# A change to a kernel

A Trainium2 kernel in raw Bass. Each change is traced through the code before it is run; then its result is given, and at the end why.

## The inputs

From the reference program:

~~~python
D_MODEL = 1024
BATCH = 1
SEQ = 256
DEPTH = 1
CHUNK = 64
D_CONV = D_MODEL
CONV_WIDTH = 31
D_SGU = D_MODEL
SGU_BLOCK = 128
SGU_GROUPS = 8
SGU_GROUP_DIM = D_SGU // SGU_GROUPS
D_IN = 2 * D_CONV + 2 * D_SGU + 2 * D_MODEL
SPLITS = (D_CONV, 2 * D_CONV, 2 * D_CONV + 2 * D_SGU, 2 * D_CONV + 2 * D_SGU + D_MODEL)
N_EXPERTS = 32
TOP_K = 4
D_EXPERT = D_MODEL
SWIGLU_LIMIT = 7.0
SWIGLU_ALPHA = 1.702
MOE_BLOCK = 128
LN_EPS = 1e-5
DEEPNORM_ALPHA = float((2 * DEPTH) ** 0.25)
DEEPNORM_BETA = float((8 * DEPTH) ** -0.25)
DEPTH_2 = 2
N_MIXERS = 2
N_POOL_LAYERS = (DEPTH_2 + 1) // 2
N_GDN_LAYERS = DEPTH_2 // 2
PLE_DIM = 256
D_FF = 4 * D_MODEL
POOL_WINDOWS = (2, 4, 8, 16)
N_POOL_GROUPS = len(POOL_WINDOWS)
POOL_GROUP = D_MODEL // N_POOL_GROUPS
GDN_HEADS = 8
GDN_HEAD_DIM = 128
GDN_KEY_DIM = GDN_HEADS * GDN_HEAD_DIM
GDN_VAL_DIM = GDN_HEADS * GDN_HEAD_DIM
GDN_CONV_DIM = 2 * GDN_KEY_DIM + GDN_VAL_DIM
CONV_WIDTH_2 = 4
RMS_EPS = 1e-6
L2_EPS = 1e-6
def setup_inputs(seed=0):
    out = dict(first_inputs(seed))
    for name, value in second_inputs(seed + 1).items():
        if name != "x":
            out[name + "_2"] = value
    return out
def setup_inputs(seed=0):
    import zlib
    import numpy as np
    out = dict(_drawn_inputs(seed))
    spreads = {}
    factors = {'b_mod': 4.473,
     'b_in': 8.0,
     'conv_b': 8.0,
     'ln_a_g': 8.0,
     'ln_a_b': 33.121,
     'b_a': 23.851,
     'ln_v_g': 8.0,
     'ln_v_b': 38.342,
     'b_s': 7.676,
     'b_b': 25.721,
     'b_out': 8.0,
     'b_router': 22.125,
     'b_gu': 8.0,
     'b_dn': 8.0,
     'post2_b': 3.048,
     'pool_b_2': 4.198,
     'gdn_norm_w_2': 25.824,
     'ple_gate_b_2': 8.0}
    for name, (base, spread) in spreads.items():
        noise = np.random.default_rng([zlib.crc32(name.encode()), seed]).standard_normal(out[name].shape)
        drawn = base * np.exp(spread * noise) if base else spread * noise
        out[name] = __import__('jax').numpy.asarray(drawn.astype(out[name].dtype))
    for name, factor in factors.items():
        out[name] = (out[name] * factor).astype(out[name].dtype)
    return out
~~~

## The kernel

This version passes the check below. Parts that the changes do not touch are left out, as marked.

~~~python
from contextlib import ExitStack
import concourse.bass as bass
from concourse import mybir
F32 = mybir.dt.float32
F32R = mybir.dt.float32r
BF16 = mybir.dt.bfloat16
I32 = mybir.dt.int32
ALU = mybir.AluOpType
ACT = mybir.ActivationFunctionType
AX = mybir.AxisListType
P = 128
BANKS = 8
BANK = 512
# ... lines 14 to 17 left out
KCH = 64
# ... lines 19 to 29 left out
def build(nc, A, out):
    S, D = A["x"].shape[1], A["x"].shape[2]
    NT = S // P
    ND = D // P
    NH = D // BANK
    TAPS = A["conv_w"].shape[1]
    PADC = TAPS - 1
    NE = A["w_router"].shape[2]
# ... lines 38 to 44 left out
    HEADS = A["gdn_a_log_2"].shape[1]
# ... lines 46 to 50 left out
    with ctx:
        def sb(name, shape, dt=F32):
            return ctx.enter_context(nc.sbuf_tensor(name, shape, dt))
        def sem(name):
            return ctx.enter_context(nc.semaphore(name))
# ... lines 56 to 64 left out
        g2_bc = sb("g2_bc", [P, D])
        cols = sb("cols", [P, BANK])
        ident = sb("ident", [P, P])
        ones = sb("ones", [P, P])
        minus_half = sb("minus_half", [P, 8])
        before = sb("before", [P, P])
        upto = sb("upto", [P, P])
        chunk_ones = sb("chunk_ones", [P, P])
        decay_mask = sb("decay_mask", [P, P])
# ... lines 74 to 105 left out
        def tok(i):
            return a(i).rearrange("p (t d) -> p t d", d=D)
        def half(i, j):
            return area[:, i * 2048 + j * 1024:i * 2048 + (j + 1) * 1024].rearrange("p (h d) -> p h d", d=P)
        def feat_r(i):
            return area_r[:, i * 2048:(i + 1) * 2048].rearrange("p (m t) -> p m t", t=S)
        def tok_r(i):
            return area_r[:, i * 2048:(i + 1) * 2048].rearrange("p (t d) -> p t d", d=D)
# ... lines 114 to 217 left out
        LATE = {name: n - PRE for name, n in first_unit.items() if n >= PRE}
# ... lines 219 to 229 left out
        def split_unit(eng, i, part):
            raw = ring[:, i % RING2, :, :]
            if part == "high":
                eng.wait_ge(w_full[i % RING2], landed_count(PRE + i))
                eng.wait_ge(w_used, PRE + NU * NE + max(i - SPLITS + 1, 0))
                nc.scalar.activation(unit_high(i), raw, ACT.Copy).then_inc(w_high, 1)
            else:
                eng.wait_ge(w_high, i + 1)
                nc.vector.tensor_tensor(unit_low(i), raw, unit_high(i), ALU.subtract).then_inc(w_split, 1)
        def split_early(eng, i, part):
            n = split_unit_of[i]
            raw = ring[:, slot_of(n), :, :]
            if part == "high":
# ... lines 243 to 245 left out
                nc.scalar.activation(unit_high(i), raw, ACT.Copy).then_inc(early_high, 1)
            else:
                eng.wait_ge(early_high, i + 1)
                nc.vector.tensor_tensor(unit_low(i), raw, unit_high(i), ALU.subtract).then_inc(early_split, 1)
        class EarlySplitter:
            def __init__(self, eng, part):
                self.eng, self.part, self.next = eng, part, 0
            def below(self, end):
                for i in range(self.next, end):
                    split_early(self.eng, i, self.part)
                self.next = max(self.next, end)
        class Splitter:
            def __init__(self, eng, part):
                self.eng, self.part, self.next = eng, part, 0
            def below(self, end):
                for i in range(self.next, min(end, len(stream) - PRE)):
                    split_unit(self.eng, i, self.part)
                self.next = max(self.next, end)
        first_group, total = {}, [0]
        def group(name, n, align=None):
            while align is not None and total[0] % BANKS != align:
                total[0] += 1
            first_group[name] = total[0]
            total[0] += n
# ... lines 270 to 276 left out
        group("pool_tok", 4)
        for i in range(2):
            if i == 1:
                group("x4T", 4)
                for s in range(6):
                    group(f"qkv{s}", 2)
                    if s:
                        group(f"qkvT{s - 1}", 2)
# ... lines 285 to 303 stand in the diff
                        if 2 * n + c > 0:
                            group(f"wS.{n}.{c}", 2)
# ... lines 306 to 314 stand in the diff
            group(f"gate_{i}", 4)
            group(f"proj_{i}", 4)
            group(f"w1_{i}", 2 * DFF // BANK)
            group(f"w2_{i}", 4)
        def G(name, i=0):
            return first_group[name] + i
        def bank(g):
            return banks[g % BANKS]
        used, at = {}, [0] * BANKS
# ... lines 324 to 341 left out
        def full(eng, g):
            eng.wait_ge(bank_full[g % BANKS], used[g])
        def emptied(eng, g):
            eng.wait_ge(bank_free[g % BANKS], used[g])
        def fills(ins, g):
            ins.then_inc(bank_full[g % BANKS], 1)
        def empties(ins, g):
            ins.then_inc(bank_free[g % BANKS], 1)
# ... lines 350 to 354 left out
        x_high = sem("x_high")
        alpha_done = sem("alpha_done")
        hid_high = sem("hid_high")
        root_asked, root_given = sem("root_asked"), sem("root_given")
# ... lines 359 to 369 left out
        dve_step = sem("dve_step")
# ... lines 371 to 389 left out
        cpad_ready = sem("cpad_ready")
        silu_ready = sem("silu_ready")
        conv4_ready = sem("conv4_ready")
# ... lines 393 to 398 stand in the diff
        for name, n in (("c", ND), ("b_mod", 48), ("b_in", 48), ("conv_b", ND), ("ln_a_g", ND), ("ln_a_b", ND),
                        ("b_a", ND), ("b_b", ND), ("b_out", ND),
                        ("gdn_conv", 3 * ND * GTAPS), ("conv_w", TAPS * ND)):
# ... lines 402 to 407 left out
        ws_raw, wsT = half(9, 0), half(9, 1)
# ... lines 409 to 412 left out
        def rows(v):
            return v.rearrange("(r n) -> r n", n=P)
# ... lines 415 to 433 stand in the diff
        h2_tok = tok(2)
        gate_diag = apad[:, :, :].rearrange("p m t -> p (m t)")[:, 0:2 * D].rearrange("p (h d) -> p h d", d=P)
# ... lines 436 to 457 left out
        s_ = {n: sm[:, i, :, :] for i, n in enumerate(
# ... lines 459 to 484 left out
        def experts(eng, steps, overflow, last_block):
            head = {eng.engine: 0} if steps is PE else None
            with nc.Fori(0, NE // EG, engines=[eng.engine], head_slot=head) as g:
                for j in range(EG):
                    n_tok = eng.value_load(counts[0:1, bass.ds(g * EG + j, 1)], min_val=0, max_val=S)
                    with eng.Fori(1, NBLK) as b:
                        with eng.If(n_tok - b * BLK > 0):
                            overflow((g, j, b))
                        with eng.Else():
                            steps.started(eng, (g, j, b))
                            eng.sem_inc(steps.sem, steps.over_len)
# ... lines 496 to 544 left out
        def _(pool):
            n = [0]
            def link(ins):
                n[0] += 1
                ins.then_inc(pool_step, 1)
                pool.wait_ge(pool_step, n[0])
# ... lines 551 to 559 left out
            def inverse_root(t):
                roots[0] += 1
                pool.wait_ge(root_asked, roots[0])
                nc.gpsimd.tensor_tensor(t, t, minus_half[:, 0:t.shape[1]], ALU.pow).then_inc(root_given, 1)
# ... lines 564 to 676 left out
        def _(pe):
# ... lines 678 to 1145 left out
            def z_half(s, h):
# ... lines 1147 to 1174 left out
            kk, qq = tok(3), tok(2)
            ev = [0]
            def dve_step_ready():
                ev[0] += 1
                pe.wait_ge(gdn_dve, ev[0])
            def heads(name, fn, qs=(0, 1), at=0, ready=None):
# ... lines 1181 to 1189 left out
            def product(l, r):
                return lambda bk, i, h: mm(bk[:, i * P:(i + 1) * P], l[:, h, :], r[:, h, :], start=True, stop=True)
            def tr(src):
                return lambda bk, i, h: mm(bk[:, i * P:(i + 1) * P], src(h), ident[:, :], is_transpose=True,
                                           start=True, stop=True)
# ... lines 1195 to 1202 stand in the diff
                ins = mm(bank(g)[:, HEADS:2 * HEADS], chunk_ones[:, :], s_["gl"][:, n, :], start=True, stop=True)
# ... lines 1204 to 1247 stand in the diff
                    r = slice(c * KCH, (c + 1) * KCH)
                    first = 2 * n + c == 0
# ... lines 1250 to 1274 stand in the diff
        def _(act):
            f = nc.scalar.activation
            n = [0]
            def link(ins):
                n[0] += 1
                ins.then_inc(act_step, 1)
                act.wait_ge(act_step, n[0])
            def load(dst, src, s):
                act.dma_start(dst, src).then_inc(s, 16)
# ... lines 1284 to 1409 left out
            late = Splitter(act, "high")
# ... lines 1411 to 1422 left out
            def ffn(i):
                w0 = LATE[f"gate{i}"]
# ... lines 1425 to 1435 left out
                w0 = LATE[f"w1_{i}"]
# ... lines 1437 to 1464 left out
            w0 = LATE["qkv"]
# ... lines 1466 to 1479 left out
            def silu_z(s):
                for t in range(NT):
                    g = G(f"z{s}", t)
                    full(act, g)
                    empties(f(tok(5)[:, t, s * BANK:(s + 1) * BANK], bank(g)[:, :], ACT.Silu), g)
            silu_z(0)
            late.below(w0 + 17)
            act.wait_ge(gdn_act, 1)
# ... lines 1488 to 1490 left out
            f(s_["sp"], s_["abs"], ACT.Ln, bias=1.0).then_inc(gdn_act, 1)
            ev = [2]
            def dve_gave():
                ev[0] += 1
                act.wait_ge(gdn_act, ev[0])
            def copy_heads(name, dst):
                for q in range(2):
                    g = G(name, q)
                    full(act, g)
                    empties(f(dst[:, 4 * q:4 * q + 4, :],
                              bank(g)[:, :].rearrange("p (h d) -> p h d", d=P), ACT.Copy), g)
            def decay_columns(n_):
                dve_gave()
# ... lines 1504 to 1534 stand in the diff
                    first = 2 * n_ + c == 0
                    for q in range(2):
                        g = G(f"o.{n_}.{c}" if first else f"wS.{n_}.{c}", q)
# ... lines 1538 to 1552 stand in the diff
        def _(dve):
            v = nc.vector
            n = [0]
            def link(ins):
                n[0] += 1
                ins.then_inc(dve_step, 1)
                dve.wait_ge(dve_step, n[0])
            roots = [0]
            def inverse_root():
                roots[0] += 1
                dve.sem_inc(root_asked, 1)
                dve.wait_ge(root_given, roots[0])
            def piece_stats(src, t, hf):
                link(v.bn_stats(stats[:, t, hf, :], src[:, t, hf * BANK:(hf + 1) * BANK]))
            def moments():
                for t in range(NT):
                    n[0] += 1
                    v.bn_aggr(mv[:, t, :], stats[:, t, :, :].rearrange("p a b -> p (a b)")).then_inc(dve_step, 1)
                dve.wait_ge(dve_step, n[0])
                link(v.tensor_scalar(rstd[:, :], mv[:, :, 1], EPS, None, ALU.add))
                dve.sem_inc(root_asked, 1)
            def root_there():
                roots[0] += 1
                dve.wait_ge(root_given, roots[0])
# ... lines 1577 to 1580 left out
            def normalise(dst, src, ready):
                moments()
                root_there()
                for t in range(NT):
                    v.tensor_scalar(dst[:, t, :], src[:, t, :], mv[:, t, 0:1], rstd[:, t:t + 1],
                                    ALU.subtract, ALU.mult).then_inc(ready, 1)
            norm = [0]
            def layer_norm(x, ready=None, after=lambda t: None):
# ... lines 1589 to 1591 left out
                for t in range(NT):
                    n[0] += 1
                    v.scalar_tensor_tensor(x[:, t, :], x[:, t, :], mv[:, t, 0:1], gain_bc[:, :],
                                           ALU.subtract, ALU.mult).then_inc(dve_step, 1)
                dve.wait_ge(dve_step, n[0])
# ... lines 1597 to 1604 left out
            def tick(s, k=1):
                dve.sem_inc(s, k)
# ... lines 1607 to 1720 left out
            def bias_thirds(r, hf):
                ps, cs = slice(NE * r, NE * (r + 1)), slice(hf * 1024, (hf + 1) * 1024)
# ... lines 1723 to 1757 left out
            def low_part(g, dst, high):
                highs[0] += 1
                dve.wait_ge(x_high, highs[0])
                full(dve, g)
                empties(v.tensor_tensor(dst, bank(g)[:, :].rearrange("p (m t) -> p m t", m=dst.shape[1])
                                        if len(dst.shape) == 3 else bank(g)[:, :], high, ALU.subtract), g)
# ... lines 1764 to 1922 left out
            for t in range(NT):
                for hf in range(NH):
                    g = G("moe", 2 * t + hf)
                    full(dve, g)
                    cs = slice(hf * BANK, (hf + 1) * BANK)
# ... lines 1928 to 1941 left out
            def ffn(i):
                w0 = LATE[f"gate{i}"]
# ... lines 1944 to 1947 left out
                for s in range(NH):
                    for t in range(NT):
# ... lines 1950 to 1952 left out
                        cs = slice(s * BANK, (s + 1) * BANK)
# ... lines 1954 to 1957 left out
                w0 = LATE[f"w1_{i}"]
# ... lines 1959 to 1976 left out
            w0 = LATE["qkv"]
# ... lines 1978 to 1981 left out
            def qkv_tokens(s):
                for t in range(NT):
                    g = G(f"qkvT{s}", t)
                    full(dve, g)
                    dst = tok(2 + s // 2)[:, t, (s % 2) * BANK:(s % 2 + 1) * BANK]
                    empties(v.tensor_copy(dst, bank(g)[:, :]), g)
            for s in range(6):
# ... lines 1989 to 1993 left out
                for j in range(GTAPS):
                    for m in range(4):
                        w = col("gdn_conv", j * 3 * ND + 4 * s + m)
                        src, dst = cp[:, s % 2, m, j:j + S], sl[s % 2][:, m, :]
# ... lines 1998 to 2009 left out
            qq, kk, vv, zz = tok(2), tok(3), tok(4), tok(5)
            def by_head(x, n_):
                return x[:, n_, :].rearrange("p (h d) -> p h d", d=P)
            def spread_head(c):
                return c.unsqueeze(2).to_broadcast([P, HEADS, P])
            def squares(x, ss, n_):
                x, ss = by_head(x, n_), s_[ss][:, n_, :]
                link(v.tensor_tensor(per_head, x, x, ALU.mult))
                link(v.tensor_reduce(ss, per_head, AX.X, ALU.add))
                link(v.tensor_scalar(ss, ss, 1e-6, None, ALU.add))
                dve.sem_inc(root_asked, 1)
            def unit_length(x, ss, n_, scale):
                x, ss = by_head(x, n_), s_[ss][:, n_, :]
                root_there()
                if scale != 1.0:
                    link(v.tensor_scalar(ss, ss, scale, None, ALU.mult))
                link(v.tensor_tensor(x, x, spread_head(ss), ALU.mult))
# ... lines 2027 to 2043 left out
            dve.wait_ge(gdn_act, 2)
            link(v.scalar_tensor_tensor(s_["sp"], s_["al"], 0.0, s_["sp"], ALU.max, ALU.add))
            link(v.scalar_tensor_tensor(s_["gl"], s_["sp"], -1.0,
                                        s_["ea"][:, 0, :].unsqueeze(1).to_broadcast([P, NT, HEADS]),
                                        ALU.mult, ALU.mult))
            ev = [2]
            def z_weighed(n_):
                z = by_head(zz, n_)
                link(v.tensor_tensor(z, z, normw_bc[:, :].unsqueeze(1).to_broadcast([P, HEADS, P]), ALU.mult))
            def decay_columns(n_):
                g = G(f"g_col.{n_}")
                full(dve, g)
                link(v.tensor_copy(s_["g"][:, n_, :], bank(g)[:, 0:HEADS]))
                empties(v.tensor_tensor(s_["kd"][:, n_, :], bank(g)[:, HEADS:2 * HEADS], s_["g"][:, n_, :],
                                        ALU.subtract), g)
                emptied(dve, g)
                tick(gdn_act)
                ev[0] += 1
            def add_o(n_, c):
                if 2 * n_ + c == 0:
                    return
                r = slice(c * KCH, (c + 1) * KCH)
                for q in range(2):
# ... lines 2067 to 2146 stand in the diff
                            full(dve, g)
                            d4 = dst[:, 4 * q:4 * q + 4, :]
                            empties(v.tensor_tensor(d4, d4, bank(g)[:, :].rearrange("p (h d) -> p h d", d=P),
# ... lines 2150 to 2212 stand in the diff
def kernel(**inputs):
    import numpy as np
    import concourse.bacc as bacc
# ... lines 2216 to 2218 left out
    for name, value in inputs.items():
        array = np.ascontiguousarray(value)
        arrays[f"in_{name}"] = array
        A[name] = nc.dram_tensor(f"in_{name}", array.shape, mybir.dt.from_np(array.dtype), kind="ExternalInput").ap()
# ... lines 2223 to 2226 left out
~~~

## The check

Each version is built for the chip and then run in the instruction-level simulator with its race detector on. The run must end, and the outputs must be finite and agree with the reference within bounds. A version can fail by a data race, a semaphore race, a deadlock, NaN or inf, wrong values, a read of memory that it has not written, or a refusal by the build. The simulator fills memory that was never written with NaN and refuses most reads of bytes that still belong to an earlier tile.

## Change 1, to the kernel above

~~~diff
--- before.py
+++ after.py
@@ -285,19 +285,25 @@
                 group("z0", 2)
                 group("ba", 1)
                 group("qkvT5", 2)
-                def ahead(n):
-                    for name, k in (("g_col", 1), ("g_row", 2), ("kT", 2), ("qT", 2)):
-                        group(f"{name}.{n}", k)
-                ahead(0)
+                def ahead(n, *names):
+                    for name, k in (("g_col", 1), ("g_row", 2), ("kT", 2), ("qT", 2), ("kbT", 2), ("AT", 2),
+                                    ("qkT", 2), ("oT", 2)):
+                        if name in names:
+                            group(f"{name}.{n}", k)
+                ahead(0, "g_col", "g_row", "kT", "qT")
+                ahead(0, "kbT")
+                group("z1", 2)
+                ahead(0, "AT", "qkT")
+                beside = {2: ("g_col", "g_row", "kT"), 3: ("qT", "kbT"), 4: ("AT",), 5: ("qkT",)}
                 for n in range(NT):
-                    for name, k in (("kbT", 2), ("z1", 2), ("AT", 2), ("qkT", 2), ("X1", 2)):
-                        if name != "z1":
-                            group(f"{name}.{n}", k)
-                        elif n == 0:
-                            group("z1", 2)
+                    group(f"X1.{n}", 2)
                     for s in range(1, 6):
                         group(f"T{s}.{n}", 2)
                         group(f"XX{s}.{n}", 4 if s < 5 else 2)
+                        if n == 0 and s in beside:
+                            ahead(1, *beside[s])
+                        if n == 1 and s == 4:
+                            ahead(0, "oT")
                     group(f"u.{n}", 2)
                     group(f"wT.{n}", 2)
                     for c in range(2):
@@ -306,9 +312,7 @@
                         if 2 * n + c < 3:
                             group(f"S.{n}.{c}", 2)
                         group(f"o.{n}.{c}", 2)
-                    if n == 0:
-                        ahead(1)
-                    group(f"oT.{n}", 2)
+                ahead(1, "oT")
                 group("gdn_out", 4)
             group(f"xT_{i}", 4)
             group(f"pT_{i}", 1)
@@ -393,6 +397,7 @@
         gdn_dve = sem("gdn_dve")
         gdn_act = sem("gdn_act")
         u_ready = sem("u_ready")
+        next_ready, g_row_exp = sem("next_ready"), sem("g_row_exp")
         pe_mark = sem("pe_mark")
         out_done = sem("out_done")
         COL, c0 = {}, 0
@@ -415,19 +420,20 @@
         window = apad[:, :, :].rearrange("p m t -> p (m t)")[:, 0:len(WINDOWS) * 3 * P]\
             .rearrange("p (g b t) -> p g b t", g=len(WINDOWS), b=3)
         pool_scale_bc, pool_b_row = a(7)[:, 0:D], a(7)[0:1, D:2 * D]
-        H = {}
-        for name, (i, j) in dict(kT=(6, 0), kbT=(6, 1), qT=(7, 0), DT=(7, 1), AT=(8, 0),
-                                 X=(8, 1), T=(9, 1), state=(10, 0), g_row=(10, 1)).items():
-            H[name] = half(i, j)
         pads = apad[:, :, :].rearrange("p m t -> p (m t)")[:, 0:2 * D].rearrange("p (j h d) -> p j h d", j=2, d=P)
-        H["qkT"], H["kbg"] = pads[:, 0, :, :], pads[:, 1, :, :]
-        inverse_T = (half(10, 0), half(9, 0))
-        per_head = g2_bc[:, :].rearrange("p (h d) -> p h d", d=P)
         state_pair = a(6).rearrange("p (h c d) -> p h c d", c=2, d=P)
         pair_parts = a(6).rearrange("p (h c j d) -> p j h c d", c=2, j=2, d=KCH)
+        qd_T, w_T = pair_parts[:, 0], pair_parts[:, 1]
         QS, WS = slice(0, KCH), slice(KCH, P)
-        H["kb"], H["qdT"], H["wT"], H["M"], H["u"], H["o"] = \
-            H["qkT"], pair_parts[:, 0], pair_parts[:, 1], H["DT"], H["T"], H["DT"]
+        per_head = g2_bc[:, :].rearrange("p (h d) -> p h d", d=P)
+        old_q = [tok(2)[:, t, :].rearrange("p (h d) -> p h d", d=P) for t in range(NT)]
+        X, T, state, o_tok = half(8, 1), half(9, 1), half(10, 0), half(7, 1)
+        u_tok = T
+        H = [dict(kb=pads[:, 0], kbg=pads[:, 1], kT=half(6, 0), kbT=half(6, 1), qT=half(7, 0), DT=half(7, 1),
+                  AT=half(8, 0), qkT=pads[:, 0], M=half(7, 1), XT=half(10, 0), g_row=half(10, 1),
+                  squares=pads[:, 0]),
+             dict(kb=half(1, 1), kbg=half(1, 1), kT=old_q[0], kbT=half(9, 0), qT=half(7, 0), DT=w_T,
+                  AT=half(9, 0), qkT=old_q[0], M=old_q[1], XT=half(8, 0), g_row=half(1, 0), squares=X)]
         def by_chunk(t):
             return t.rearrange("p h (c d) -> p h c d", c=2)
         w3, w6, w7 = a(3), a(6), a(7)
@@ -1195,8 +1201,7 @@
             def both_emptied(name):
                 for q in range(2):
                     emptied(pe, G(name, q))
-            def rows_and_transposes(n):
-                dve_step_ready()
+            def decay_products(n):
                 g = G(f"g_col.{n}")
                 claim(pe, g)
                 mm(bank(g)[:, 0:HEADS], upto[:, :], s_["gl"][:, n, :], start=True, stop=True)
@@ -1204,44 +1209,47 @@
                 fills(ins, g)
                 heads(f"g_row.{n}", lambda bk, i, h: mm(bk[:, i * P:(i + 1) * P], per_head[:, h, :], upto[:, :],
                                                         start=True, stop=True))
+            def k_transposed(n):
                 heads(f"kT.{n}", tr(lambda h: kk[:, n, h * P:(h + 1) * P]))
+            def q_transposed(n):
                 heads(f"qT.{n}", tr(lambda h: qq[:, n, h * P:(h + 1) * P]))
-            for n in range(NT):
-                XT = inverse_T[n]
-                if n == 0:
-                    rows_and_transposes(0)
-                dve_step_ready()
-                heads(f"kbT.{n}", tr(lambda h: H["kb"][:, h, :]))
-                if n == 0:
-                    z_half(1, 0)
+            def kb_transposed(n):
+                heads(f"kbT.{n}", tr(lambda h: H[n]["kb"][:, h, :]))
+            def k_by_kb(n):
                 both_emptied(f"kT.{n}")
                 both_emptied(f"kbT.{n}")
-                heads(f"AT.{n}", product(H["kT"], H["kbT"]))
+                heads(f"AT.{n}", product(H[n]["kT"], H[n]["kbT"]))
+            def k_by_q(n):
                 both_emptied(f"qT.{n}")
-                heads(f"qkT.{n}", product(H["kT"], H["qT"]))
-                if n == 0:
-                    z_half(1, 1)
+                heads(f"qkT.{n}", product(H[n]["kT"], H[n]["qT"]))
+            def o_transposed(n):
+                heads(f"oT.{n}", tr(lambda h: o_tok[:, h, :]))
+            def inverse(n, beside):
+                XT, M = H[n]["XT"], H[n]["M"]
                 dve_step_ready()
-                heads(f"X1.{n}", tr(lambda h, XT=XT: XT[:, h, :]))
+                heads(f"X1.{n}", tr(lambda h: XT[:, h, :]))
                 for s in range(1, 6):
                     dve_step_ready()
-                    heads(f"T{s}.{n}", product(H["M"], H["X"]),
+                    heads(f"T{s}.{n}", product(M, X),
                           ready=lambda q: emptied(pe, G(f"X1.{n}", q) if s == 1 else G(f"XX{s - 1}.{n}", 2 * q)))
                     for q in range(2):
                         emptied(pe, G(f"T{s}.{n}", q))
                         if s < 5:
                             if s > 1:
                                 emptied(pe, G(f"XX{s - 1}.{n}", 2 * q + 1))
-                            heads(f"XX{s}.{n}", product(XT, H["T"]), (q,), at=q)
-                            heads(f"XX{s}.{n}", product(H["T"], XT), (q,), at=q + 1)
+                            heads(f"XX{s}.{n}", product(XT, T), (q,), at=q)
+                            heads(f"XX{s}.{n}", product(T, XT), (q,), at=q + 1)
                         else:
                             emptied(pe, G(f"XX{s - 1}.{n}", 2 * q + 1))
-                            heads(f"XX{s}.{n}", product(H["T"], XT), (q,))
+                            heads(f"XX{s}.{n}", product(T, XT), (q,))
+                    beside(s)
+            def chunks(n):
+                XT = H[n]["XT"]
                 dve_step_ready()
                 vb = tok(4)[:, n, :].rearrange("p (h d) -> p h d", d=P)
                 kd = tok(3)[:, n, :].rearrange("p (h d) -> p h d", d=P)
                 heads(f"u.{n}", product(XT, vb))
-                heads(f"wT.{n}", product(H["kbg"], XT))
+                heads(f"wT.{n}", product(H[n]["kbg"], XT))
                 both_emptied(f"u.{n}")
                 both_emptied(f"wT.{n}")
                 for c in range(2):
@@ -1250,25 +1258,54 @@
                     if not first:
                         dve_step_ready()
                         heads(f"wS.{n}.{c}", lambda bk, i, h: mm(
-                            bk[:, i * P:(i + 1) * P], state_pair[:, h, c, :], H["state"][:, h, :],
+                            bk[:, i * P:(i + 1) * P], state_pair[:, h, c, :], state[:, h, :],
                             start=True, stop=True))
                     def u_half(q):
                         if not first:
                             pe.wait_ge(u_ready, 2 * (2 * n + c - 1) + q + 1)
                     if 2 * n + c < 3:
                         heads(f"S.{n}.{c}", lambda bk, i, h: mm(
-                            bk[:, i * P:(i + 1) * P], kd[r, h, :], H["u"][r, h, :], start=True, stop=True),
+                            bk[:, i * P:(i + 1) * P], kd[r, h, :], u_tok[r, h, :], start=True, stop=True),
                             ready=u_half)
                     heads(f"o.{n}.{c}", lambda bk, i, h: mm(
-                        bk[r, i * P:(i + 1) * P], H["qkT"][r, h, r], H["u"][r, h, :], start=True, stop=True),
+                        bk[r, i * P:(i + 1) * P], H[n]["qkT"][r, h, r], u_tok[r, h, :], start=True, stop=True),
                         ready=u_half)
-                if n == 0:
-                    rows_and_transposes(1)
-                dve_step_ready()
-                heads(f"oT.{n}", tr(lambda h: H["o"][:, h, :]))
+            def beside_first(s):
+                if s == 2:
+                    pe.wait_ge(next_ready, 1)
+                    decay_products(1)
+                    k_transposed(1)
+                elif s == 3:
+                    q_transposed(1)
+                    pe.wait_ge(next_ready, 2)
+                    kb_transposed(1)
+                elif s == 4:
+                    k_by_kb(1)
+                elif s == 5:
+                    k_by_q(1)
+            def beside_second(s):
+                if s == 4:
+                    pe.wait_ge(next_ready, 3)
+                    o_transposed(0)
+            dve_step_ready()
+            decay_products(0)
+            k_transposed(0)
+            q_transposed(0)
+            dve_step_ready()
+            kb_transposed(0)
+            z_half(1, 0)
+            k_by_kb(0)
+            k_by_q(0)
+            z_half(1, 1)
+            inverse(0, beside_first)
+            chunks(0)
+            inverse(1, beside_second)
+            chunks(1)
+            dve_step_ready()
+            o_transposed(1)
             for n in range(NT):
                 both_emptied(f"oT.{n}")
-            oT = (tok_r(2), tok_r(3))
+            oT = (tok_r(4), tok_r(3))
             token_major_late("gdn_out", "gdn_out", lambda k, t: parts_of(oT, t, slice(k * P, (k + 1) * P)), C)
             ffn(1)
         @block.scalar
@@ -1504,31 +1541,17 @@
                 link(f(s_["eg"][:, n_, :], s_["g"][:, n_, :], ACT.Exp))
                 f(s_["kd"][:, n_, :], s_["kd"][:, n_, :], ACT.Exp).then_inc(gdn_act, 1)
                 ev[0] += 1
-            def copies(n_):
-                copy_heads(f"kT.{n_}", H["kT"])
-                copy_heads(f"qT.{n_}", H["qT"])
-            for n_ in range(NT):
-                if n_ == 0:
-                    decay_columns(0)
-                dve_gave()
-                link(f(H["DT"], H["DT"], ACT.Exp))
-                f(H["g_row"], H["g_row"], ACT.Exp).then_inc(gdn_act, 1)
-                ev[0] += 1
-                if n_ == 0:
-                    copies(0)
-                copy_heads(f"kbT.{n_}", H["kbT"])
-                if n_ == 0:
-                    silu_z(1)
-                copy_heads(f"X1.{n_}", H["X"])
+            def inverse_copies(n_, beside):
+                copy_heads(f"X1.{n_}", X)
                 for s in range(1, 6):
-                    copy_heads(f"T{s}.{n_}", H["T"])
-                    if n_ == 1 and s < 3:
-                        late.below(w0 + 17 + s)
-                copy_heads(f"u.{n_}", H["u"])
+                    copy_heads(f"T{s}.{n_}", T)
+                    beside(s)
+            def chunk_copies(n_):
+                copy_heads(f"u.{n_}", u_tok)
                 for q in range(2):
                     g = G(f"wT.{n_}", q)
                     full(act, g)
-                    empties(f(H["wT"][:, 4 * q:4 * q + 4, :, :],
+                    empties(f(w_T[:, 4 * q:4 * q + 4, :, :],
                               bank(g)[:, :].rearrange("p (h c d) -> p h c d", c=2, d=KCH), ACT.Copy), g)
                 for c in range(2):
                     r = slice(c * KCH, (c + 1) * KCH)
@@ -1538,15 +1561,47 @@
                         full(act, g)
                         if not first:
                             act.wait_ge(u_ready, 2 * (2 * n_ + c - 1) + q + 1)
-                        empties(f(H["o"][r, 4 * q:4 * q + 4, :],
+                        empties(f(o_tok[r, 4 * q:4 * q + 4, :],
                                   bank(g)[r if first else QS, :].rearrange("p (h d) -> p h d", d=P), ACT.Copy), g)
-                if n_ == 0:
-                    copies(1)
-                    decay_columns(1)
+            def o_high(n_):
                 for q in range(2):
                     g = G(f"oT.{n_}", q)
                     full(act, g)
-                    f(tok_r(2)[:, n_, q * BANK:(q + 1) * BANK], bank(g)[:, :], ACT.Copy).then_inc(x_high, 1)
+                    f(tok_r(4)[:, n_, q * BANK:(q + 1) * BANK], bank(g)[:, :], ACT.Copy).then_inc(x_high, 1)
+            def beside_first(s):
+                if s == 2:
+                    for q in range(2):
+                        g = G("g_row.1", q)
+                        full(act, g)
+                        f(H[1]["g_row"][:, 4 * q:4 * q + 4, :],
+                          bank(g)[:, :].rearrange("p (h d) -> p h d", d=P), ACT.Exp).then_inc(g_row_exp, 1)
+                    copy_heads("kT.1", H[1]["kT"])
+                elif s == 3:
+                    dve_gave()
+                    link(f(H[1]["DT"], H[1]["DT"], ACT.Exp))
+                    link(f(s_["eg"][:, 1, :], s_["g"][:, 1, :], ACT.Exp))
+                    f(s_["kd"][:, 1, :], s_["kd"][:, 1, :], ACT.Exp).then_inc(gdn_act, 1)
+                    ev[0] += 1
+                    copy_heads("qT.1", H[1]["qT"])
+                    copy_heads("kbT.1", H[1]["kbT"])
+            def beside_second(s):
+                if s < 3:
+                    late.below(w0 + 17 + s)
+                if s == 4:
+                    o_high(0)
+            decay_columns(0)
+            dve_gave()
+            link(f(H[0]["DT"], H[0]["DT"], ACT.Exp))
+            f(H[0]["g_row"], H[0]["g_row"], ACT.Exp).then_inc(gdn_act, 1)
+            ev[0] += 1
+            for nm in ("kT", "qT", "kbT"):
+                copy_heads(f"{nm}.0", H[0][nm])
+            silu_z(1)
+            inverse_copies(0, beside_first)
+            chunk_copies(0)
+            inverse_copies(1, beside_second)
+            chunk_copies(1)
+            o_high(1)
             late.below(w0 + 20)
             ffn(1)
         @block.vector
@@ -2067,80 +2122,63 @@
                     emptied(dve, G(f"wS.{n_}.{c}", q))
                     g = G(f"o.{n_}.{c}", q)
                     full(dve, g)
-                    d4 = H["o"][r, 4 * q:4 * q + 4, :]
+                    d4 = o_tok[r, 4 * q:4 * q + 4, :]
                     empties(v.tensor_tensor(d4, d4, bank(g)[r, :].rearrange("p (h d) -> p h d", d=P), ALU.add), g)
             def masked_by(i):
                 return level[:, i, :].unsqueeze(1).to_broadcast([P, HEADS, P])
-            for n_ in range(NT):
-                XT = inverse_T[n_]
-                if n_ == 0:
-                    link(v.tensor_copy(per_head, spread_head(s_["gl"][:, 0, :])))
-                    tick(gdn_dve)
-                link(v.tensor_tensor(H["kb"], by_head(kk, n_), spread_head(s_["beta"][:, n_, :]), ALU.mult))
-                tick(gdn_dve)
-                if n_ == 0:
-                    decay_columns(0)
-                dve.wait_ge(gdn_act, ev[0] + 1)
-                ev[0] += 1
+            def decay_rows(n_):
+                link(v.tensor_copy(per_head, spread_head(s_["gl"][:, n_, :])))
+            def beta_k(n_):
+                link(v.tensor_tensor(H[n_]["kb"], by_head(kk, n_), spread_head(s_["beta"][:, n_, :]), ALU.mult))
+            def decay_logs(n_, q, freed):
+                g = G(f"g_row.{n_}", q)
+                for i in range(4):
+                    h = 4 * q + i
+                    ps, mask, dst = bank(g)[:, i * P:(i + 1) * P], decay_mask[:, :], H[n_]["DT"][:, h]
+                    if len(dst.shape) == 3:
+                        ps, mask = (t.rearrange("p (c d) -> p c d", c=2) for t in (ps, mask))
+                    if i == 3:
+                        freed()
+                    ins = v.scalar_tensor_tensor(dst, ps, s_["g"][:, n_, h:h + 1], mask, ALU.subtract, ALU.add)
+                    if i < 3:
+                        n[0] += 1
+                        ins.then_inc(dve_step, 1)
+                dve.wait_ge(dve_step, n[0])
+                empties(ins, g)
+                emptied(dve, g)
+            def weigh_v_and_k(n_):
+                link(v.tensor_tensor(by_head(vv, n_), by_head(vv, n_), spread_head(s_["beta"][:, n_, :]), ALU.mult))
+                link(v.tensor_tensor(H[n_]["kbg"], H[n_]["kb"], spread_head(s_["eg"][:, n_, :]), ALU.mult))
+            def weigh_kd(n_):
+                link(v.tensor_tensor(by_head(kk, n_), by_head(kk, n_), spread_head(s_["kd"][:, n_, :]), ALU.mult))
+            def decayed(nm, n_):
+                DT = H[n_]["DT"]
                 for q in range(2):
-                    g = G(f"g_row.{n_}", q)
+                    g = G(f"{nm}.{n_}", q)
                     full(dve, g)
-                    link(v.tensor_copy(H["g_row"][:, 4 * q:4 * q + 4, :],
-                                       bank(g)[:, :].rearrange("p (h d) -> p h d", d=P)))
-                    for i in range(4):
-                        h = 4 * q + i
-                        ins = v.scalar_tensor_tensor(H["DT"][:, h, :], bank(g)[:, i * P:(i + 1) * P],
-                                                     s_["g"][:, n_, h:h + 1], decay_mask[:, :],
-                                                     ALU.subtract, ALU.add)
-                        if i < 3:
-                            n[0] += 1
-                            ins.then_inc(dve_step, 1)
-                    dve.wait_ge(dve_step, n[0])
-                    empties(ins, g)
+                    dq = DT[:, 4 * q:4 * q + 4]
+                    empties(v.tensor_tensor(by_chunk(H[n_][nm][:, 4 * q:4 * q + 4, :]),
+                                            bank(g)[:, :].rearrange("p (h c d) -> p h c d", c=2, d=KCH),
+                                            dq if len(dq.shape) == 4 else by_chunk(dq), ALU.mult), g)
                     emptied(dve, g)
-                tick(gdn_act)
-                ev[0] += 1
-                dve.wait_ge(gdn_act, ev[0] + 1)
-                ev[0] += 1
-                link(v.tensor_tensor(by_head(vv, n_), by_head(vv, n_), spread_head(s_["beta"][:, n_, :]), ALU.mult))
-                link(v.tensor_tensor(H["kbg"], H["kb"], spread_head(s_["eg"][:, n_, :]), ALU.mult))
-                for nm, dst in (("AT", H["AT"]), ("qkT", H["qkT"])):
-                    for q in range(2):
-                        g = G(f"{nm}.{n_}", q)
-                        full(dve, g)
-                        empties(v.tensor_tensor(dst[:, 4 * q:4 * q + 4, :],
-                                                bank(g)[:, :].rearrange("p (h d) -> p h d", d=P),
-                                                H["DT"][:, 4 * q:4 * q + 4, :], ALU.mult), g)
-                        emptied(dve, g)
-                link(v.tensor_tensor(by_head(kk, n_), by_head(kk, n_), spread_head(s_["kd"][:, n_, :]), ALU.mult))
-                for q in range(2):
-                    full(dve, G(f"qkT.{n_}", q))
-                link(v.tensor_tensor(H["qdT"], by_chunk(H["qT"]), by_chunk(H["g_row"]), ALU.mult))
-                link(v.tensor_tensor(H["M"], H["AT"], masked_by(0), ALU.mult))
-                link(v.tensor_tensor(XT, ident[:, :].unsqueeze(1).to_broadcast([P, HEADS, P]), H["M"],
+            def decayed_q(n_):
+                link(v.tensor_tensor(qd_T, by_chunk(H[n_]["qT"]), by_chunk(H[n_]["g_row"]), ALU.mult))
+            def level_mask(n_, i):
+                link(v.tensor_tensor(H[n_]["M"], H[n_]["AT"], masked_by(i), ALU.mult))
+            def first_inverse(n_):
+                level_mask(n_, 0)
+                link(v.tensor_tensor(H[n_]["XT"], ident[:, :].unsqueeze(1).to_broadcast([P, HEADS, P]), H[n_]["M"],
                                      ALU.subtract))
-                tick(gdn_dve)
-                link(v.tensor_tensor(H["M"], H["AT"], masked_by(1), ALU.mult))
-                tick(gdn_dve)
+            def inverse(n_, beside):
                 for s in range(1, 6):
                     if s < 5:
                         for q in range(2):
                             full(dve, G(f"T{s}.{n_}", q))
-                        link(v.tensor_tensor(H["M"], H["AT"], masked_by(s + 1), ALU.mult))
+                        level_mask(n_, s + 1)
                         tick(gdn_dve)
-                        if n_ == 0:
-                            if s == 1:
-                                squares(qq, "ssq", 1)
-                            if s == 2:
-                                unit_length(qq, "ssq", 1, P ** -0.5)
-                            if s == 3:
-                                squares(kk, "ssk", 1)
-                            if s == 4:
-                                unit_length(kk, "ssk", 1, 1.0)
-                        if n_ == 1 and s < 4:
-                            late.below(w0 + 16 + s)
+                    beside(s)
                     for q in range(2):
-                        todo = [(2 * q, H["X"]), (2 * q + 1, XT)] if s < 5 else [(q, XT)]
+                        todo = [(2 * q, X), (2 * q + 1, H[n_]["XT"])] if s < 5 else [(q, H[n_]["XT"])]
                         full(dve, G(f"XX{s}.{n_}", todo[-1][0]))
                         for i, dst in todo:
                             g = G(f"XX{s}.{n_}", i)
@@ -2150,63 +2188,154 @@
                                                     ALU.subtract), g)
                             emptied(dve, g)
                 tick(gdn_dve)
-                for s in range(NH):
-                    for t in range(NT):
-                        emptied(dve, G(f"z{s}", t))
-                z_weighed(n_)
-                for c in range(2):
-                    r = slice(c * KCH, (c + 1) * KCH)
-                    if 2 * n_ + c > 0:
-                        tick(gdn_dve)
-                        for q in range(2):
-                            emptied(dve, G(f"u.{n_}", q))
-                            g = G(f"wS.{n_}.{c}", q)
-                            full(dve, g)
-                            d4 = H["u"][r, 4 * q:4 * q + 4, :]
-                            v.tensor_tensor(d4, d4, bank(g)[WS, :].rearrange("p (h d) -> p h d", d=P),
-                                            ALU.subtract).then_inc(u_ready, 1)
-                    if c == 1:
-                        add_o(n_, 0)
-                    if 2 * n_ + c < 3:
-                        for q in range(2):
-                            g = G(f"S.{n_}.{c}", q)
-                            full(dve, g)
-                            if 2 * n_ + c == 0:
-                                empties(v.tensor_copy(H["state"][:, 4 * q:4 * q + 4, :],
-                                                      bank(g)[:, :].rearrange("p (h d) -> p h d", d=P)), g)
-                            else:
-                                for i in range(4):
-                                    h = 4 * q + i
-                                    ins = v.scalar_tensor_tensor(
-                                        H["state"][:, h, :], H["state"][:, h, :],
-                                        H["g_row"][:, h, (c + 1) * KCH - 1:(c + 1) * KCH],
-                                        bank(g)[:, i * P:(i + 1) * P], ALU.mult, ALU.add)
-                                    if i < 3:
-                                        n[0] += 1
-                                        ins.then_inc(dve_step, 1)
-                                dve.wait_ge(dve_step, n[0])
-                                empties(ins, g)
-                            emptied(dve, g)
-                add_o(n_, 1)
+            def less_state(n_, c):
+                r = slice(c * KCH, (c + 1) * KCH)
+                for q in range(2):
+                    emptied(dve, G(f"u.{n_}", q))
+                    g = G(f"wS.{n_}.{c}", q)
+                    full(dve, g)
+                    d4 = u_tok[r, 4 * q:4 * q + 4, :]
+                    v.tensor_tensor(d4, d4, bank(g)[WS, :].rearrange("p (h d) -> p h d", d=P),
+                                    ALU.subtract).then_inc(u_ready, 1)
+            def next_state(n_, c):
+                for q in range(2):
+                    g = G(f"S.{n_}.{c}", q)
+                    full(dve, g)
+                    if 2 * n_ + c == 0:
+                        empties(v.tensor_copy(state[:, 4 * q:4 * q + 4, :],
+                                              bank(g)[:, :].rearrange("p (h d) -> p h d", d=P)), g)
+                    else:
+                        for i in range(4):
+                            h = 4 * q + i
+                            ins = v.scalar_tensor_tensor(
+                                state[:, h, :], state[:, h, :],
+                                H[n_]["g_row"][:, h, (c + 1) * KCH - 1:(c + 1) * KCH],
+                                bank(g)[:, i * P:(i + 1) * P], ALU.mult, ALU.add)
+                            if i < 3:
+                                n[0] += 1
+                                ins.then_inc(dve_step, 1)
+                        dve.wait_ge(dve_step, n[0])
+                        empties(ins, g)
+                    emptied(dve, g)
+            def o_complete(n_):
                 for c in range(2):
                     for q in range(2):
                         emptied(dve, G(f"o.{n_}.{c}", q))
-                if n_ == 0:
-                    link(v.tensor_copy(per_head, spread_head(s_["gl"][:, 1, :])))
-                    tick(gdn_dve)
+            def o_squares(n_):
                 so = s_["sso"][:, n_, :]
-                link(v.tensor_tensor(H["X"], H["o"], H["o"], ALU.mult))
-                link(v.tensor_reduce(so, H["X"], AX.X, ALU.add))
+                link(v.tensor_tensor(H[n_]["squares"], o_tok, o_tok, ALU.mult))
+                link(v.tensor_reduce(so, H[n_]["squares"], AX.X, ALU.add))
                 link(v.tensor_scalar(so, so, 1.0 / P, 1e-6, ALU.mult, ALU.add))
-                inverse_root()
-                link(v.tensor_tensor(H["o"], H["o"], spread_head(so), ALU.mult))
-                link(v.tensor_tensor(H["o"], H["o"], by_head(zz, n_), ALU.mult))
-                tick(gdn_dve)
-                if n_ == 0:
-                    decay_columns(1)
+                dve.sem_inc(root_asked, 1)
+            def o_unit(n_):
+                root_there()
+                link(v.tensor_tensor(o_tok, o_tok, spread_head(s_["sso"][:, n_, :]), ALU.mult))
+            def o_gated(n_):
+                link(v.tensor_tensor(o_tok, o_tok, by_head(zz, n_), ALU.mult))
+            def o_low(n_):
                 for q in range(2):
                     cs = slice(q * BANK, (q + 1) * BANK)
-                    low_part(G(f"oT.{n_}", q), tok_r(3)[:, n_, cs], tok_r(2)[:, n_, cs])
+                    low_part(G(f"oT.{n_}", q), tok_r(3)[:, n_, cs], tok_r(4)[:, n_, cs])
+            def beside_first(s):
+                if s == 1:
+                    unit_length(qq, "ssq", 1, P ** -0.5)
+                    unit_length(kk, "ssk", 1, 1.0)
+                    decay_rows(1)
+                    tick(next_ready)
+                elif s == 2:
+                    beta_k(1)
+                    tick(next_ready)
+                elif s == 3:
+                    g = G("g_col.1")
+                    full(dve, g)
+                    link(v.tensor_copy(s_["g"][:, 1, :], bank(g)[:, 0:HEADS]))
+                    empties(v.tensor_tensor(s_["kd"][:, 1, :], bank(g)[:, HEADS:2 * HEADS], s_["g"][:, 1, :],
+                                            ALU.subtract), g)
+                    emptied(dve, g)
+                    for q in range(2):
+                        full(dve, G("g_row.1", q))
+                        decay_logs(1, q, lambda: dve.wait_ge(g_row_exp, q + 1))
+                    tick(gdn_act)
+                    ev[0] += 1
+                elif s == 5:
+                    dve.wait_ge(gdn_act, ev[0] + 1)
+                    ev[0] += 1
+                    decayed("AT", 1)
+            def beside_second(s):
+                if s == 1:
+                    decayed_q(1)
+                    o_squares(0)
+                elif s == 2:
+                    o_unit(0)
+                elif s == 3:
+                    o_gated(0)
+                    tick(next_ready)
+                elif s == 4:
+                    late.below(w0 + 17)
+            decay_rows(0)
+            tick(gdn_dve)
+            beta_k(0)
+            tick(gdn_dve)
+            decay_columns(0)
+            dve.wait_ge(gdn_act, ev[0] + 1)
+            ev[0] += 1
+            for q in range(2):
+                g = G("g_row.0", q)
+                full(dve, g)
+                link(v.tensor_copy(H[0]["g_row"][:, 4 * q:4 * q + 4, :],
+                                   bank(g)[:, :].rearrange("p (h d) -> p h d", d=P)))
+                decay_logs(0, q, lambda: None)
+            tick(gdn_act)
+            ev[0] += 1
+            dve.wait_ge(gdn_act, ev[0] + 1)
+            ev[0] += 1
+            weigh_v_and_k(0)
+            decayed("AT", 0)
+            decayed("qkT", 0)
+            weigh_kd(0)
+            decayed_q(0)
+            first_inverse(0)
+            tick(gdn_dve)
+            level_mask(0, 1)
+            tick(gdn_dve)
+            squares(qq, "ssq", 1)
+            squares(kk, "ssk", 1)
+            inverse(0, beside_first)
+            decayed("qkT", 1)
+            for s in range(NH):
+                for t in range(NT):
+                    emptied(dve, G(f"z{s}", t))
+            z_weighed(0)
+            weigh_v_and_k(1)
+            next_state(0, 0)
+            tick(gdn_dve)
+            first_inverse(1)
+            less_state(0, 1)
+            weigh_kd(1)
+            next_state(0, 1)
+            tick(gdn_dve)
+            level_mask(1, 1)
+            tick(gdn_dve)
+            add_o(0, 1)
+            o_complete(0)
+            inverse(1, beside_second)
+            tick(gdn_dve)
+            z_weighed(1)
+            o_low(0)
+            late.below(w0 + 18)
+            less_state(1, 0)
+            next_state(1, 0)
+            tick(gdn_dve)
+            late.below(w0 + 19)
+            less_state(1, 1)
+            add_o(1, 0)
+            add_o(1, 1)
+            o_complete(1)
+            o_squares(1)
+            o_unit(1)
+            o_gated(1)
+            tick(gdn_dve)
+            o_low(1)
             residual("gdn_out", ALPHA2, between=lambda hf: late.below(w0 + 20 + 2 * hf))
             layer_norm(x_tok, x_ready)
             ffn(1)
~~~

### Trace

1. The hunks, in order.
- Group table: `kbT` and `AT` of tile 1 move between the `XX{s}.0` groups and `qkT` of tile 1 behind `XX5.0`, and `oT.0` moves behind `XX4.1`. All PSUM bank numbers shift.
- Semaphores: adds `next_ready` and `g_row_exp`.
- Buffers: `H` becomes one dict per tile. Tile 1 uses halves of area 1, `old_q`, `half(9, 0)`, `half(8, 0)`, and `DT=w_T` inside area 6.
- PE: split into functions, with tile 1's products issued in `beside_first` and `o_transposed(0)` in `beside_second`. `oT` is now areas 4 and 3.
- ACT: `g_row.1` is exponentiated straight from PSUM, then `kT.1`, `qT.1`, `kbT.1` are copied inside inverse 0. `o_high` writes area 4.
- DVE: `decay_logs` with a `freed` callback, and a new order of all steps.

2. Does group order equal PE order? Table: g_col, g_row, kT, qT, kbT, z1, AT, qkT of tile 0, X1.0, then T/XX with `{2: g_col g_row kT, 3: qT kbT, 4: AT, 5: qkT}`. PE issues the same after each `XX{s}`, and `beside_second(4)` issues `oT.0` after `XX4.1`. The table agrees. `z_half(1, 0)` and `(1, 1)` keep their places relative to kbT, AT and qkT.

3. Do the `gdn_dve` counts meet? PE waits: 1 before decay products, 2 before kbT.0, 3 X1.0, 4 to 8 T1..T5.0, 9 `chunks(0)`, 10 wS.0.1, 11 X1.1, 12 to 16 T1..T5.1, 17 `chunks(1)`, 18 and 19 its wS, 20 oT.1. DVE ticks: 1 decay_rows, 2 beta_k, 3 first_inverse(0), 4 level_mask(0,1), 5 to 8 in the loop, 9 at the end of `inverse(0)`, 10 after next_state(0,0), 11 after next_state(0,1), 12 level_mask(1,1), 13 to 16 in the loop, 17 at the end of inverse(1), 18 after it, 19 after next_state(1,0), 20 after o_gated(1). Twenty on each side, with the right meaning for each.

4. Deadlock inside inverse 0? DVE s=3 needs g_col.1 and g_row.1, issued by PE after XX2. Its `g_row_exp` wait needs ACT at s=2, which follows the T2 copies. ACT at s=3 then waits for the DVE `tick(gdn_act)`, which needs nothing later from ACT. PE's kbT.1 needs `next_ready` 2, ticked at DVE s=2. AT.1 needs kbT.1 emptied by ACT s=3. No cycle. In inverse 1, oT.0 needs `next_ready` 3, ticked at DVE s=3. wT.1 reuses oT.0's banks (oT 2, T5 2, XX5 2, u 2, then wT). `o_low(0)` empties them after tick 18 without needing wT.1. It closes.

5. g_row.1 in PSUM: who reads the bank? ACT: `full(act, g)` then `f(H[1]["g_row"]..., bank(g)..., ACT.Exp).then_inc(g_row_exp, 1)`. DVE: `full(dve, G("g_row.1", q))`, then `decay_logs(1, q, lambda: dve.wait_ge(g_row_exp, q + 1))`. The callback runs only `if i == 3`. So the DVE reads for i = 0, 1, 2 are issued with nothing but the full count ahead of them, the same count that starts ACT. Both engines read one bank in all quadrants, unordered. The Trainium skill, "PSUM — Partial Sum Buffer", says any two engines on one bank and quadrant at once collide, ScalarE read against VectorE read included. The wait at i=3 protects only the release of the bank by `empties(ins, g)`. This is a bank conflict on the chip; whether the simulator charges read against read is not shown by the printed lines.

6. Late binding of `q` in that lambda: it is called inside the same trip, so the value is right.

7. In-place pairs of tile 1. `kbT` and `AT` share half(9,0): `decayed("AT", 1)` writes heads 4q..4q+3 after AT.1.q is full, while PE may still read heads 4..7 of kbT; those are disjoint for q=0. `kT` and `qkT` share old_q[0], with the same per-head argument, and AT.1 precedes qkT.1 on PE. `kb` and `kbg` share half(1,1): kbg is written after DVE has seen AT.1 full, so after kbT.1's transposes. M over old_q[1] comes after qT.1 was read. XT over half(8,0) comes after the last `level_mask(0, 5)`. These close.

8. Area 1: its other users lie in lines left out. First tile 1 writes come after z1's matmuls in PE order; no further statement is possible.

9. `DT=w_T` for tile 1. Writers: `decay_logs(1)`, then ACT `Exp` at s=3. Readers: `decayed("AT", 1)` at DVE s=5, and `decayed("qkT", 1)`, which stands after `inverse(0, beside_first)`. But w_T is also the destination of tile 0: `f(w_T[:, 4 * q:4 * q + 4, :, :], bank(g)...)` in `chunk_copies(0)`. What holds this write behind the second reader?

10. ACT waits only `full(act, wT.0.q)`. PE issues wT.0 in `chunks(0)` after `dve_step_ready()` number 9. Tick 9 is the last line of DVE's `inverse(0)`, before `decayed("qkT", 1)`. So the tick does not cover the qkT read.

11. Could the bank claim cover it? Sequence: AT.1, XX? Corrected: AT.1 stands after XX4.0, then T5.0 (2), XX5.0 (2), qkT.1 (2), u.0 (2), wT.0 (2). With qkT.1 on banks b, b+1: XX5 on b-2, b-1; T5 on b-4, b-3; AT.1 on b-6, b-5; u.0 on b+2, b+3 reuses AT.1; wT.0 on b+4, b+5 reuses T5.0, emptied by ACT itself. Only o.0.0 comes back to qkT.1's banks, later than wT.0. The claim gives no order either.

12. Could ACT's own queue? Before wT.0 it runs `copy_heads("u.0", u_tok)`, which waits on PE alone. Its last wait on DVE is at s=3. PE's own `both_emptied` on u.0 and wT.0 comes after both products. So ACT's write of w_T heads 4q.. and DVE's read of `DT[:, 4 * q:4 * q + 4]` for qkT.1 have no semaphore path between them. A late DVE would multiply by wT.0 in place of the decay. This is a write against a read of the same SBUF bytes, unordered.

13. Remaining places. The qd_T half is read by wS.0.1 through state_pair; `decayed_q(1)` runs in inverse(1) after `o_complete(0)`, hence after wS.0.1. o_high into area 4 row 0 follows u.0's product. o_low(0) into area 3 row 0 follows S.0.1. `squares=pads[:,0]` for tile 0 follows o.0.1's matmuls. Root requests stay in the order qq, kk, o0, o1.

14. Weighing. Counts, group order and liveness hold. Two accesses are unordered: the shared reads of the g_row.1 bank at s=3 (met first), and ACT's w_T write against DVE's qkT.1 decay read (a plain SBUF race by missing order). Any ordering-based detector reports the second; only a detector that needs actual overlap could let both through, since DVE has a head start of the u.0 and wT.0 products. The forecast is a data race.

Verdict before the run: it fails with a data race (chance of passing: 24 in 100).

### Result

The version failed with a data race.

~~~text
PsumBankConflict: PSUM bank conflict (core 0): DVE READ(bank2) and the earlier Activation READ(bank2) both use PSUM bank 2, partitions 0-31, and nothing orders them: the earlier instruction is Activation instruction #382 and engine DVE is only synchronized with Activation instructions through #381.
Prior Instruction I-8703 : ACT Activation wait:S[bank_full2]>=24 out=[dt.float32@area_set+2048:[[22528, 128], [1, 512]]] in=[dt.float32@bank2_set:[[512, 128], [1, 512]], 0, 1, 0] func=ActivationFunctionType.Exp  update:S[g_row_exp]++1
Current Instruction I-11003 : DVE TensorScalarPtr wait:S[bank_full2]>=24 out=[dt.float32@area_set+12352:[[22528, 128], [128, 2], [1, 64]]] in=[dt.float32@bank2_set:[[512, 128], [1, 128]], dt.float32@sm_set+104:[[256, 128], [1, 1]], dt.float32@decay_mask_set:[[128, 128], [1, 128]]] op0=AluOpType.subtract reverse0=False op1=AluOpType.add reverse1=False apply_transpose=False is_tensor_scalar_addr=False is_scalar_tensor_tensor=True is_tensor_tensor_scan=False negate_second_output=False  update:S[dve_step]++1
~~~

## Trying a fix

Step 5 found it: bank2 holds a `g_row.1` half; I-8703 is the ACT `Exp`, I-11003 a DVE read in `decay_logs`, both waiting only for `bank_full2` 24. `g_row_exp` must precede every read. Step 12's `w_T` race is cured by reading `DT` before tick 9.

~~~diff
--- before.py
+++ after.py
@@ -2255,5 +2255,6 @@
                     for q in range(2):
                         full(dve, G("g_row.1", q))
-                        decay_logs(1, q, lambda: dve.wait_ge(g_row_exp, q + 1))
+                        dve.wait_ge(g_row_exp, q + 1)
+                        decay_logs(1, q, lambda: None)
                     tick(gdn_act)
                     ev[0] += 1
@@ -2262,4 +2263,5 @@
                     ev[0] += 1
                     decayed("AT", 1)
+                    decayed("qkT", 1)
             def beside_second(s):
                 if s == 1:
@@ -2302,5 +2304,4 @@
             squares(kk, "ssk", 1)
             inverse(0, beside_first)
-            decayed("qkT", 1)
             for s in range(NH):
                 for t in range(NT):
~~~

DVE now starts each `g_row.1` half after ACT's `Exp` on it, and both `DT` reads finish before tick 9, which releases `wT.0`. Waiting for `qkT.1` before emptying `XX5.0` cannot lock: `qkT.1` takes the last two `XX4.0` banks, emptied at s=4. Tick counts stay. The remaining risk is a conflict hidden behind the first, likely over area 1, whose other users are left out. Chance of passing: 77 in 100.

The patched version passed the check.

The run confirms that the patched order passes; the patched version was not run on a chip. The patch cures the fault. Waiting before the first `decay_logs` read supplies the missing edge. Moving `decayed("qkT", 1)` gives up its overlap with the `u.0` and `wT.0` products and puts it before the `XX5.0` subtractions. No run tested that hunk alone, so its need rests on the code. The doubt about area 1 brought no failure.

## Why change 1 failed

The deciding rule is on the PSUM page of the Trainium skill: a ScalarE and a VectorE read of one bank and quadrant at the same time collide, and the readers mostly get wrong data. Before the change, DVE alone read `g_row.1`: it copied the bank into `H["g_row"]` and ACT exponentiated that SBUF copy. On a chip the harm comes whenever the two reads overlap, which nothing forbade.

The trace in hindsight. Step 5 decided it, and its doubt is settled: the checker does charge a read against a read. Step 5 is wrong in one detail: the wait at `i == 3` also ordered the fourth read of a half behind ACT's `Exp`, so only the first three reads were open. The counts of step 3 and the bank offsets of step 11 hold on recounting. Step 1 is false where it says that all PSUM bank numbers shift: the groups up to `XX2.0` keep their numbers, and so do those from `T5.1` on, because groups were only moved between these places. Its list of moved groups also leaves out `g_col`, `g_row`, `kT` and `qT` of tile 1.

The second fault, of steps 9 to 12, was not reached by the failing run. It follows from the code alone. The patched version closes it by ending both `DT` reads before tick 9, which PE awaits before it issues `wT.0`. Step 8 rested on left-out lines, and the passing run showed no fault there.

To carry over. When a second engine begins to use a PSUM bank directly, check that each of its accesses is ordered against every access of the first engine to the same bank and quadrant, reads against reads included, and not only the access that releases the bank. When a buffer gains a second life under a new name, check that its next writer is ordered after every reader of the earlier life.
